# A change to a kernel

A Trainium2 kernel in raw Bass. Each change is traced through the code before it is run; then its result is given, and at the end why.

## The inputs

From the reference program:

~~~python
D_MODEL = 1024
BATCH = 1
SEQ = 256
DEPTH = 1
DEC_BATCH = 1
DEC_SEQ = 1024
PAST_LEN = 128
D_MIX = D_MODEL
POOL_WIDTH = D_MIX // 2
POOL_WINDOWS = (2, 4, 8, 16)
POOL_GROUP = POOL_WIDTH // len(POOL_WINDOWS)
MLSTM_WIDTH = D_MIX - POOL_WIDTH
MLSTM_HEADS = 4
MLSTM_HEAD_DIM = MLSTM_WIDTH // MLSTM_HEADS
CHUNK = 128
N_GATE_COLS = 4 * MLSTM_HEADS
OFF_POOL = 0
OFF_Q = OFF_POOL + POOL_WIDTH
OFF_K = OFF_Q + MLSTM_WIDTH
OFF_V = OFF_K + MLSTM_WIDTH
OFF_O = OFF_V + MLSTM_WIDTH
OFF_G = OFF_O + MLSTM_WIDTH
P_IN = OFF_G + N_GATE_COLS
N_GROUPS = 4
EXPERTS_PER_GROUP = 8
N_EXPERTS = N_GROUPS * EXPERTS_PER_GROUP
TOP_K_INNER = 2
D_EXPERT = D_MODEL // 2
MOE_BLOCK = 128
EPS = 1e-6
kernel_name = "hymba_pool_mlstm_hmoe_encoder"
_drawn_inputs = setup_inputs
def setup_inputs(seed: int = 0) -> dict:
    key = jax.random.key(seed)
    ks = jax.random.split(key, 20)
    f32 = jnp.float32
    nrm = lambda k, shape, s: jax.random.normal(k, shape, f32) * s
    H = MLSTM_HEADS
    i_bias = nrm(ks[6], (DEPTH, 2 * H), 0.1)
    f_bias = jnp.tile(jnp.linspace(3.0, 6.0, H, dtype=f32), 2)[None, :] + nrm(ks[7], (DEPTH, 2 * H), 0.1)
    return {
        "x_prompt": nrm(ks[0], (BATCH, SEQ, D_MODEL), 1.0),
        "x_sample": nrm(ks[1], (DEC_BATCH, DEC_SEQ, D_MODEL), 1.0),
        "norm1_g": 1.0 + nrm(ks[2], (DEPTH, D_MODEL), 0.05),
        "w_in": nrm(ks[3], (DEPTH, D_MODEL, P_IN), D_MODEL ** -0.5),
        "pool_w": nrm(ks[4], (DEPTH, len(POOL_WINDOWS), POOL_GROUP, POOL_GROUP), POOL_GROUP ** -0.5),
        "pool_scale": 1.0 + nrm(ks[5], (DEPTH, POOL_WIDTH), 0.1),
        "gate_b": jnp.concatenate([i_bias, f_bias], axis=-1),
        "head_norm_g": 1.0 + nrm(ks[8], (DEPTH, MLSTM_WIDTH), 0.05),
        "w_out": nrm(ks[9], (DEPTH, D_MIX, D_MODEL), D_MIX ** -0.5),
        "norm2_g": 1.0 + nrm(ks[10], (DEPTH, D_MODEL), 0.05),
        "router_group_w": nrm(ks[11], (DEPTH, D_MODEL, N_GROUPS), D_MODEL ** -0.5),
        "router_group_b": nrm(ks[12], (DEPTH, N_GROUPS), 0.01),
        "router_expert_w": nrm(ks[13], (DEPTH, D_MODEL, N_GROUPS, EXPERTS_PER_GROUP), D_MODEL ** -0.5),
        "router_expert_b": nrm(ks[14], (DEPTH, N_GROUPS, EXPERTS_PER_GROUP), 0.01),
        "expert_w_gate": nrm(ks[15], (DEPTH, N_EXPERTS, D_MODEL, D_EXPERT), D_MODEL ** -0.5),
        "expert_w_up": nrm(ks[16], (DEPTH, N_EXPERTS, D_MODEL, D_EXPERT), D_MODEL ** -0.5),
        "expert_w_down": nrm(ks[17], (DEPTH, N_EXPERTS, D_EXPERT, D_MODEL), D_EXPERT ** -0.5),
        "final_norm_g": 1.0 + nrm(ks[18], (D_MODEL,), 0.05),
    }
def setup_inputs(seed=0):
    import zlib
    import numpy as np
    out = dict(_drawn_inputs(seed))
    spreads = {}
    factors = {'router_group_b': 3.399, 'router_expert_b': 3.554}
    for name, (base, spread) in spreads.items():
        noise = np.random.default_rng([zlib.crc32(name.encode()), seed]).standard_normal(out[name].shape)
        drawn = base * np.exp(spread * noise) if base else spread * noise
        out[name] = __import__('jax').numpy.asarray(drawn.astype(out[name].dtype))
    for name, factor in factors.items():
        out[name] = (out[name] * factor).astype(out[name].dtype)
    return out
~~~

## The kernel

This version passes the check below. Parts that the changes do not touch are left out, as marked.

~~~python
from contextlib import ExitStack
import numpy as np
import concourse.bass as bass
from concourse import mybir
F32 = mybir.dt.float32
F32R = mybir.dt.float32r
BF16 = mybir.dt.bfloat16
I32 = mybir.dt.int32
ALU = mybir.AluOpType
ACT = mybir.ActivationFunctionType
AX = mybir.AxisListType
P = 128
KB = 1024
EPS = 1e-6
MASKED = -1e30
def build(nc, x_prompt, x_sample, norm1_g, w_in, pool_w, pool_scale, gate_b, head_norm_g, w_out,
# ... lines 17 to 20 left out
    T = S0 + S1
    NT = T // P
    C0 = S0 // P
    KD = D // P
    NG = pool_w.shape[1]
    WINDOWS = (2, 4, 8, 16)
    H = head_norm_g.shape[1] // P
    PW, MW = NG * P, H * P
    GR = router_group_w.shape[2]
    EPG = router_expert_w.shape[3]
    E = GR * EPG
    F = expert_w_gate.shape[3]
    KF = F // P
    NL = GR + E
    CAP = T
    SEGS = [(0, 512), (512, 512), (1024, 256)]
    assert (NT, KD, NG, H, KF, E) == (10, 8, 4, 4, 4, 32) and D == 1024
    xn2_dram = nc.dram_tensor("xn2_scratch", (T, D), F32).ap()
    y_dram = nc.dram_tensor("expert_rows", (2 * T + P, D), F32).ap()
    list_dram = nc.dram_tensor("row_lists", (E * CAP, 1), I32).ap()
    pooled_dram = nc.dram_tensor("pooledT", (PW, T), F32).ap()
    ogate_dram = nc.dram_tensor("ogateT", (MW, T), F32).ap()
# ... lines 43 to 48 left out
    def const(name, shape, dt=F32):
        size = int(np.prod(shape[1:])) * (2 if dt == BF16 else 4)
        off = top[0]
        top[0] += (size + 31) // 32 * 32
        return at(name, off, shape, dt)
    ident = const("ident", [P, P])
    identb = const("identb", [P, P], BF16)
    maskb = const("maskb", [P, 2, P], BF16)
    laterb = const("laterb", [P, P], BF16)
    onesb = const("onesb", [P, P], BF16)
    zero_row = const("zero_row", [64, P])
    edge = const("edge", [P, NG, 16])
    wpool = const("wpool", [P, NG, P])
    pscale = const("pscale", [P, NG])
    hgain = const("hgain", [P, H])
    gbias = const("gbias", [64, 2])
    rw = const("rw", [P, KD, NL])
    rbias = const("rbias", [P, NL])
    ramp_i = const("ramp_i", [P, EPG + E], I32)
    ramp = const("ramp", [P, EPG])
    ebase = const("ebase", [P, E])
    rowval = const("rowval", [P, 2, NT], I32)
    epsc = const("epsc", [P, 1])
    onec = const("onec", [P, 1])
    cols = const("cols", [P, NT, 3, 8])
    decay = const("decay", [P, 8, NT])
# ... lines 75 to 82 stand in the diff
    mlast = const("mlast", [64, NT])
    rgs = const("rgs", [P, NT, GR])
    rd21 = const("rd21", [P, NT])
    wts = const("wts", [P, 4, NT])
    chosen = const("chosen", [P, NT, E], BF16)
    half_steps = const("half_steps", [1, 4], I32)
    R0 = (top[0] + 63) // 64 * 64
    X0 = R0
    xT_hi = at("xT_hi", X0, [P, KD, T], F32R)
    xT_lo = at("xT_lo", X0 + 40 * KB, [P, KD, T], F32R)
# ... lines 93 to 97 left out
    qT = at("qT", Q0, [P, H, T], F32)
    kT = at("kT", Q0 + 20 * KB, [P, H, T], F32)
    v = at("v", Q0 + 40 * KB, [P, NT, H, P + 1], F32)
# ... lines 101 to 110 left out
    g_i, g_f, g_e, g_b, g_m = (at(n, A0 + 5 * KB * i, [64, T], F32)
                               for i, n in enumerate(("g_i", "g_f", "g_e", "g_b", "g_m")))
    V0 = Q0 + 40 * KB + 4 * NT * H * (P + 1)
# ... lines 114 to 118 left out
    state = at("state", X0 + 72 * KB, [P, 2, H, P + 1], F32)
# ... lines 120 to 137 left out
    og = at("og", X0 + 76 * KB, [P, 2, H, P], F32)
# ... lines 139 to 166 left out
    psum = nc.alloc_psum_tensor("psum", [P, 8, 512], F32)
# ... lines 168 to 170 left out
    with ctx:
        ctx.enter_context(nc.allow_non_contiguous_dma(reason="one word to a partition"))
        def sem(name):
            return ctx.enter_context(nc.semaphore(name))
        consts_in, g1_in, list_set = sem("consts_in"), sem("g1_in"), sem("list_set")
        x_load = [sem(f"x_load{i}") for i in range(3)]
        w_load = [sem(f"w_load{i}") for i in range(2)]
        ev_out = [sem(f"ev_out{i}") for i in range(4)]
        pool_step, consts_done, bias_zero, edges_done, gate_slot_zero = (
            sem(n) for n in ("pool_step", "consts_done", "bias_zero", "edges_done", "gate_slot_zero"))
        sq_done, root_done, xn_done, xt_ready, xhi_done, xlo_done = (
            sem(n) for n in ("sq_done", "root_done", "xn_done", "xt_ready", "xhi_done", "xlo_done"))
# ... lines 183 to 191 stand in the diff
        wohi_done, wolo_done = sem("wohi_done"), sem("wolo_done")
        c_in = [sem(f"c_in{i}") for i in range(2)]
        g2_in = sem("g2_in")
        xc_in = [sem(f"xc_in{i}") for i in range(2)]
        hsum_done, hss_done, hroot_done, hrecip_done, hn_done, hT_ready, mixf_done, mixhi_done, mixlo_done = (
            sem(n) for n in ("hsum_done", "hss_done", "hroot_done", "hrecip_done", "hn_done", "hT_ready", "mixf_done",
                             "mixhi_done", "mixlo_done"))
        out_ready, x1_done, x1root_done, xn2_done, xn2T_ready, xn2T_done, logits_ready, logits_taken = (
            sem(n) for n in ("out_ready", "x1_done", "x1root_done", "xn2_done", "xn2T_ready", "xn2T_done", "logits_ready",
# ... lines 201 to 220 left out
        U, G, O, K, Q, VV = 0, NG, NG + 1, NG + 1 + H, NG + 1 + 2 * H, NG + 1 + 3 * H
        NSL = VV + H
        COL = {U: 0, Q: PW, K: PW + MW, VV: PW + 2 * MW, O: PW + 3 * MW}
# ... lines 224 to 227 left out
        for first, count, kind in ((U, NG, "u"), (G, 1, "g"), (O, H, "o"), (K, H, "k"), (Q, H, "q")):
            for s in range(len(SEGS)):
                proj += [(kind, first + c, s) for c in range(count)]
                if kind == "o" and s < 2:
# ... lines 232 to 234 left out
        def act_results(n):
            return sum(kind in "ukq" for kind, _, _ in proj[:n])
# ... lines 237 to 249 left out
        for n, (kind, m, s) in enumerate(proj):
            if kind == "o":
# ... lines 252 to 286 left out
        def _(sp):
            def slice_in(m):
                if m >= 2:
                    sp.wait_ge(wlo_done, m - 1)
                if m == G:
                    sp.wait_ge(gate_slot_zero, 1)
                    for blk in range(4):
                        c = GATES + H * blk
                        sp.dma_start(w_st[:, m % 2, :, 32 * blk:32 * blk + H],
                                     w_in[0, :, c:c + H].rearrange("(p k) n -> p k n", k=KD)).then_inc(w_load[m % 2], 16)
# ... lines 297 to 303 left out
            for dst, src in (
# ... lines 305 to 309 left out
                (rbias[:, 0:GR], router_group_b[0:1, :].broadcast_to([P, GR])),
                (rbias[:, GR:NL], router_expert_b[0:1].rearrange("a g e -> a (g e)").broadcast_to([P, E])),
# ... lines 312 to 314 left out
            for d in range(2):
                for kind in range(2):
                    c = kind * 2 * H + d * H
                    sp.dma_start(gbias[32 * d:32 * d + H, kind:kind + 1],
                                 gate_b[0:1, c:c + H].rearrange("a h -> h a")).then_inc(consts_in, 16)
# ... lines 320 to 332 left out
            sp.dma_start(g2_b[:, :], norm2_g[0:1, :].broadcast_to([P, D])).then_inc(g2_in, 16)
# ... lines 334 to 371 left out
            last = 2 * n_half - 1
            for c in range(4):
                down_in(last_piece(last, c), last, c)
            sp.wait_ge(y_out, 32 * n_half)
            sp.dma_start(gf_b[:, :], final_norm_g.rearrange("(a d) -> a d", a=1).broadcast_to([P, D])).then_inc(gf_in, 16)
            for t in range(NT):
                for k in range(2):
                    sp.dma_start(f_y[:, t, k, :], y_dram[k * T + t * P:k * T + (t + 1) * P, :]).then_inc(f_in[t], 16)
# ... lines 380 to 384 left out
        def _(pool):
# ... lines 386 to 389 left out
            for t in range(3):
                x_in_tile(t)
                if t == 0:
                    pool.dma_start(g1_b[:, :], norm1_g[0:1, :].broadcast_to([P, D])).then_inc(g1_in, 16)
            pool.memset(gbias[:, :], 0.0).then_inc(bias_zero, 1)
            pool.memset(ident[:, :], 0.0).then_inc(pool_step, 1)
            pool.memset(epsc[:, :], EPS).then_inc(consts_done, 1)
            pool.memset(onec[:, :], 1.0).then_inc(consts_done, 1)
            pool.wait_ge(pool_step, 1)
            pool.affine_select(out=ident[:, :], in_=ident[:, :], compare_op=ALU.not_equal, fill=1.0, base=0,
                               pattern=[[-1, P]], channel_multiplier=1).then_inc(consts_done, 1)
            for t in range(3, NT):
                x_in_tile(t)
            pool.memset(zero_row[:, :], 0.0).then_inc(consts_done, 1)
            pool.memset(onesb[:, :], 1.0).then_inc(consts_done, 1)
# ... lines 405 to 408 left out
            pool.affine_select(out=identb[:, :], in_=identb[:, :], compare_op=ALU.not_equal, fill=1.0, base=0,
                               pattern=[[-1, P]], channel_multiplier=1).then_inc(consts_done, 1)
            for d, sign in enumerate((1, -1)):
                pool.affine_select(out=maskb[:, d, :], in_=maskb[:, d, :], compare_op=ALU.is_ge, fill=MASKED, base=0,
                                   pattern=[[sign, P]], channel_multiplier=-sign).then_inc(consts_done, 1)
            pool.affine_select(out=laterb[:, :], in_=laterb[:, :], compare_op=ALU.is_ge, fill=0.0, base=-1,
                               pattern=[[1, P]], channel_multiplier=-1).then_inc(consts_done, 1)
# ... lines 416 to 420 left out
            pool.iota(rowval[:, :, :], pattern=[[T, 2], [P, NT]], base=0, channel_multiplier=1).then_inc(consts_done, 1)
            pool.iota(sentinel[:, :], pattern=[[0, E * CAP // 80 // P], [1, P]], base=2 * T,
# ... lines 423 to 426 left out
            pool.tensor_copy(ramp[:, :], ramp_i[:, 0:EPG]).then_inc(consts_done, 1)
            pool.tensor_copy(ebase[:, :], ramp_i[:, EPG:EPG + E]).then_inc(consts_done, 1)
            pool.dma_start(list_dram.rearrange("(q n) a -> q (n a)", q=80), sentinel[:, :]).then_inc(list_set, 16)
            for i, (kind, c, s) in enumerate(ring):
                a, n = SEGS[s]
                dram = ogate_dram if kind == "o" else pooled_dram
# ... lines 433 to 435 left out
            for t in order:
                pool.wait_ge(h_done, complete_after(t))
                pool.tensor_tensor(h_fb[:, 0, t, :], h_fb[:, 0, t, :], h_fb[:, 1, t, :], ALU.add).then_inc(hsum_done, 1)
# ... lines 439 to 485 left out
                list_in(2 * j + 2, 0)
                rows_in(2 * j + 2, 0)
                rows_out(2 * j - 1, 1)
            rows_out(2 * n_half - 2, 0)
            rows_out(2 * n_half - 1, 1)
        @block.tensor
        def _(pe):
            def product3(out, a, b, start, stop):
                (a_hi, a_lo), (b_hi, b_lo) = a, b
# ... lines 495 to 502 stand in the diff
                    pe.wait_ge(xlo_done, t - 1)
                for k in range(KD):
                    last = pe.transpose(psum[:, 4 + 2 * (t % 2) + k // 4, (k % 4) * P:(k % 4 + 1) * P],
                                        xn[:, t % 2, k:D:KD], ident[:, :])
                last.then_inc(xt_ready, 1)
            pe.wait_ge(consts_done, 3)
            for t in range(4):
                x_transposes(t)
            def mix_pooled(g):
                pe.wait_ge(pooled, g + 1)
                for s in range(len(SEGS)):
# ... lines 514 to 519 left out
                    for col, seq, m in parts:
                        first = pos[seq] + a + col - (S0 if seq else 0)
                        last = pe.matmul(out[:, col:col + m], wpool[:, g, :], u_ext[:, g, first:first + m],
                                         start=True, stop=True)
                    last.then_inc(mixer_ready, 1)
            pe.wait_ge(consts_in, 16 * 11)
            for n, (kind, m, s) in enumerate(proj):
# ... lines 527 to 530 left out
                for k in range(KD):
                    last = product3(psum[:, n % 4, 0:length], (w_hi[:, m % 4, k, :], w_lo[:, m % 4, k, :]),
                                    (xT_hi[:, k, a:a + length], xT_lo[:, k, a:a + length]), k == 0, k == KD - 1)
                last.then_inc(proj_ready, 1)
                if n < NT - 4:
                    x_transposes(4 + n)
                for g in mixer_after.get(n, ()):
                    mix_pooled(g)
                if kind == "o" and n + 1 < NPROJ and proj[n + 1][0] == "k":
                    pe.wait_ge(ev_full, place["a", NG - 1, 2] + 1)
                    pe.wait_ge(rows_ready, 1)
                    for c in range(NT):
                        for kind, row in enumerate((g_m, g_i, g_b)):
                            o = (c % 3) * 108 + kind * 36
                            last = pe.transpose(psum[:, 4 + c // 3, o:o + 36], row[0:36, c * P:(c + 1) * P],
# ... lines 546 to 552 stand in the diff
                n = NPROJ + t
                if t == 0:
                    pe.wait_ge(wlo_done, NSL)
                bank_free(pe, n)
                for k in range(KD):
                    tok = slice(t * P, (t + 1) * P)
                    last = product3(psum[:, n % 4, :], (xT_hi[:, k, tok], xT_lo[:, k, tok]),
                                    (w_hi[:, :, k, :], w_lo[:, :, k, :]), k == 0, k == KD - 1)
                last.then_inc(proj_ready, 1)
            def unit_scores(n):
                step, pair, d, ck = unit(n)
                tok = slice(ck * P, (ck + 1) * P)
                heads = (2 * pair, 2 * pair + 1)
                if n >= 2:
                    pe.wait_ge(qi_done, n - 1)
                for hh_, h in enumerate(heads):
                    pe.transpose(psum[:, 4 * d, hh_ * P:(hh_ + 1) * P], kT[:, h, tok], ident[:, :])
                for hh_, h in enumerate(heads):
                    last = pe.matmul(psum[:, 4 * d, (2 + hh_) * P:(3 + hh_) * P], kT[:, h, tok], qT[:, h, tok],
                                     start=True, stop=True)
                last.then_inc(kq_ready, 1)
# ... lines 574 to 583 stand in the diff
                heads = (2 * pair, 2 * pair + 1)
                pe.wait_ge(qi_done, n + 1)
                if n >= 2:
                    pe.wait_ge(h_done, n - 1)
                    pe.wait_ge(state_done, n - 1)
                for hh_, h in enumerate(heads):
                    out = psum[:, 4 * d + 2, hh_ * (P + 1):(hh_ + 1) * (P + 1)]
                    pe.matmul(out, qi[:, d, hh_, :], state[:, d, h, :], start=True, stop=False)
                    last = pe.matmul(out, sT[:, d, hh_, :], v[:, ck, h, :], start=False, stop=True)
                if carries(step):
                    for hh_, h in enumerate(heads):
                        last = pe.matmul(psum[:, 4 * d + 3, hh_ * (P + 1):(hh_ + 1) * (P + 1)], uk[:, d, hh_, :],
                                         v[:, ck, h, :], start=True, stop=True)
                last.then_inc(kv_ready, 1)
            pe.wait_ge(v_took, NT)
            pe.wait_ge(v_ones, 1)
            pe.wait_ge(state_zero, 1)
            pe.wait_ge(cols_done, 1)
# ... lines 602 to 606 left out
            def h_transposes(i):
# ... lines 608 to 610 left out
                for k in range(H):
                    last = pe.transpose(psum[:, 4, k * P:(k + 1) * P], h_fb[:, 0, order[i], k * P:(k + 1) * P],
                                        ident[:, :])
                last.then_inc(hT_ready, 1)
            def out_rows(t, half):
# ... lines 616 to 619 left out
                for k in range(KD):
                    c = slice(half * 512, (half + 1) * 512)
                    last = product3(psum[:, 2 * (t % 2) + half, :], (mix_hi[:, t % 2, k, :], mix_lo[:, t % 2, k, :]),
                                    (wo_hi[:, k, c], wo_lo[:, k, c]), k == 0, k == KD - 1)
                if half == 1:
                    last.then_inc(out_ready, 1)
            def xn2_transposes(t):
# ... lines 627 to 629 left out
                for k in range(KD):
                    last = pe.transpose(psum[:, 5 + k // 4, (k % 4) * P:(k % 4 + 1) * P], xn2[:, t % 2, k:D:KD],
                                        ident[:, :])
                last.then_inc(xn2T_ready, 1)
            def router(t, ranks_read):
# ... lines 635 to 639 left out
                for k in range(KD):
                    last = pe.matmul(psum[:, 7, 0:NL], xn2T[:, k, :], rw[:, k, :], start=(k == 0), stop=(k == KD - 1))
                last.then_inc(logits_ready, 1)
# ... lines 643 to 650 left out
            pe.wait_ge(consts_done, N_CONST)
# ... lines 652 to 670 left out
            for t in range(NT):
                last = pe.matmul(psum[:, 7, 128:128 + E], onesb[:, :], chosen[:, t, :], start=(t == 0), stop=(t == NT - 1))
            last.then_inc(count_ready, 1)
            def ex_transposes(i, b):
                pe.wait_ge(gx_load[b], slot_loads(i, b))
                wait(pe, exlo_done, i)
                for k in range(KD):
                    last = pe.transpose(psum[:, 2 + k // 4, (k % 4) * P:(k % 4 + 1) * P], gx[:, b, k:D:KD], ident[:, :])
                last.then_inc(ext_ready, 1)
            def gate_up(i, b):
                pe.wait_ge(exlo_done, i + 1)
                wait(pe, h_ready, i)
                for c in range(8):
                    number, _, r, _ = gu_piece(i, c)
                    pe.wait_ge(elo_done, number + 1)
                    for kk in range(2):
                        k = 2 * (c // 2) + kk
                        last = product3(psum[:, c % 2, :], (ex_hi[:, b, k, :], ex_lo[:, b, k, :]),
                                        (e_hi[:, r, kk, :], e_lo[:, r, kk, :]), k == 0, k == KD - 1)
                    last.then_inc(piece_used, 1)
            def down(piece, i):
# ... lines 692 to 694 left out
                for c in range(4):
                    number, _, r, _ = piece(c)
                    pe.wait_ge(elo_done, number + 1)
                    for half in range(2):
                        last = product3(psum[:, 4 + half, :], (ht_hi[:, c, :], ht_lo[:, c, :]),
                                        (e_hi[:, r, half, :], e_lo[:, r, half, :]), c == 0, c == 3)
                    last.then_inc(piece_used, 1)
            def h_turn(i):
                pe.wait_ge(h_ready, i + 1)
                for k in range(KF):
                    last = pe.transpose(psum[:, 6, k * P:(k + 1) * P], hh[:, k:F:KF], ident[:, :])
                last.then_inc(ht_ready, 1)
# ... lines 707 to 723 left out
        def _(act):
            steps = [0]
            def link(ins):
                steps[0] += 1
                ins.then_inc(act_step, 1)
                act.wait_ge(act_step, steps[0])
            def w_part(m):
# ... lines 731 to 733 left out
                act.activation(w_hi[:, m % 4, :, :], w_st[:, m % 2, :, :], ACT.Copy).then_inc(whi_done, 1)
            def x_part(t):
                act.wait_ge(xt_ready, t + 1)
                b = 4 + 2 * (t % 2)
                for half in range(2):
                    ins = act.activation(xT_hi[:, 4 * half:4 * half + 4, t * P:(t + 1) * P],
                                         psum[:, b + half, :].rearrange("p (k n) -> p k n", k=4), ACT.Copy)
# ... lines 741 to 744 left out
            def take(n):
                kind, m, s = proj[n]
                a, length = SEGS[s]
                src = psum[:, n % 4, 0:length]
                if kind != "g":
                    act.wait_ge(proj_ready, n + 1)
                if kind == "u":
                    act.wait_ge(pads_zero, 1)
                    parts = [(0, pos[0], S0), (S0, pos[1], length - S0)] if s == 0 else [(0, pos[1] + a - S0, length)]
                    for col, first, w in parts:
                        ins = act.activation(u_ext[:, m, first:first + w], src[:, col:col + w], ACT.Copy)
                    ins.then_inc(act_took, 1)
                elif kind == "o":
                    i = place["o", m - O, s]
                    ring_slot(i)
                    act.activation(ev[:, i % 4, 0:length], src, ACT.Sigmoid).then_inc(ev_full, 1)
# ... lines 761 to 767 stand in the diff
                    act.activation(qT[:, m - Q, a:a + length], src, ACT.Copy).then_inc(act_took, 1)
                if s == len(SEGS) - 1 and m + 4 < NSL:
                    w_part(m + 4)
                if kind == "o" and m == O + 1 and s == 0:
                    act.wait_ge(g_abs, 1)
                    act.activation(g_e[:, :], g_e[:, :], ACT.Exp).then_inc(g_exp, 1)
                    act.wait_ge(g_exp, 1)
                    act.activation(g_e[:, :], g_e[:, :], ACT.Ln, bias=onec[0:64, :], scale=1.0).then_inc(g_ln, 1)
                for g in mixer_after.get(n, ()):
                    for s2 in range(len(SEGS)):
# ... lines 778 to 780 left out
                        act.activation(ev[:, i % 4, 0:SEGS[s2][1]], psum[:, 4 + (3 * g + s2) % 4, 0:SEGS[s2][1]],
                                       ACT.Copy, scale=pscale[:, g:g + 1]).then_inc(ev_full, 1)
            act.wait_ge(consts_done, 2)
# ... lines 784 to 800 left out
            act.wait_ge(turned, 1)
            act.wait_ge(dec_ready, 1)
            for b in range(4):
                cs = min(3, NT - 3 * b)
                for kind in range(3):
                    for d in range(2):
                        src = psum[:, 4 + b, 0:cs * 108].rearrange("p (c r) -> p c r", c=cs)
                        o = kind * 36 + 32 * d
                        act.activation(cols[:, 3 * b:3 * b + cs, kind, d * H:(d + 1) * H], src[:, :, o:o + H],
                                       ACT.Exp if kind else ACT.Copy)
            act.activation(decay[:, :, :], psum[:, 7, 256:256 + 2 * H * NT].rearrange("p (r c) -> p r c", r=2 * H),
                           ACT.Exp).then_inc(cols_done, 1)
            for t in range(NT):
                act.wait_ge(proj_ready, NPROJ + t + 1)
                src = psum[:, (NPROJ + t) % 4, :].rearrange("p (h n) -> p h n", h=H)
                if t == 0:
                    act.wait_ge(v_ones, 1)
                act.activation(v[:, t, 0:H - 1, 0:P], src[:, 1:H, :], ACT.Copy)
                act.activation(v[:, t, H - 1, 0:P], src[:, 0, :], ACT.Copy).then_inc(v_took, 1)
            for i in range(4):
                act.wait_ge(ev_out[i], 16 * len(ring[i::4]))
            act.wait_ge(cols_done, 1)
            def head_squares(i):
                t = order[i]
                act.wait_ge(hsum_done, i + 1)
                for h in range(H):
# ... lines 827 to 830 left out
            for n in range(NU):
# ... lines 832 to 838 left out
                for hh_ in range(2):
                    r = d * H + 2 * pair + hh_
                    ins = act.activation(uk[:, d, hh_, :], psum[:, 4 * d, hh_ * P:(hh_ + 1) * P], ACT.Copy,
# ... lines 842 to 846 left out
                for hh_ in range(2):
                    r = d * H + 2 * pair + hh_
                    ins = act.activation(wgt[:, d, hh_, :], psum[:, 4 * d + 1, hh_ * P:(hh_ + 1) * P], ACT.Exp,
                                         bias=cols[:, ck, 0, r:r + 1])
                ins.then_inc(wgt_done, 1)
                if n % 4 == 3 and step < KD:
                    i = step
                    act.wait_ge(wo_load[i % 2], 16 * (i // 2 + 1))
                    act.activation(wo_hi[:, i, :], w_st[:, i % 2, :, :].rearrange("p k n -> p (k n)"),
                                   ACT.Copy).then_inc(wohi_done, 1)
# ... lines 857 to 860 left out
            def norm_heads(i):
# ... lines 862 to 864 left out
                for h in range(H):
                    ins = act.activation(h_fb[:, 0, t, h * P:(h + 1) * P], h_fb[:, 0, t, h * P:(h + 1) * P], ACT.Copy,
                                         scale=hstat[:, 1, i, h:h + 1])
                ins.then_inc(hn_done, 1)
            def mix_hi_part(i):
# ... lines 870 to 872 left out
                act.activation(mix_hi[:, i % 2, :, :], mixf[:, i % 2, :, :], ACT.Copy).then_inc(mixhi_done, 1)
# ... lines 874 to 880 left out
            def xn2T_part(i):
# ... lines 882 to 884 left out
                for half in range(2):
                    ins = act.activation(xn2T[:, 4 * half:4 * half + 4, :],
                                         psum[:, 5 + half, :].rearrange("p (k n) -> p k n", k=4), ACT.Copy)
# ... lines 888 to 908 left out
            act.activation(rgs[:, :, :], rgs[:, :, :], ACT.Exp)
            act.activation(rd21[:, :], rd21[:, :], ACT.Exp).then_inc(wexp_done, 1)
            def hi_part(piece):
# ... lines 912 to 914 left out
                act.activation(e_hi[:, r, :, :], e_st[:, slot, :, :], ACT.Copy).then_inc(ehi_done, 1)
            def ex_hi_part(i, b):
                act.wait_ge(ext_ready, i + 1)
                for half in range(2):
                    ins = act.activation(ex_hi[:, b, 4 * half:4 * half + 4, :],
                                         psum[:, 2 + half, :].rearrange("p (k n) -> p k n", k=4), ACT.Copy)
                ins.then_inc(exhi_done, 1)
            def ht_hi_part(i):
                act.wait_ge(ht_ready, i + 1)
                act.activation(ht_hi[:, :, :], psum[:, 6, :].rearrange("p (k n) -> p k n", k=KF),
                               ACT.Copy).then_inc(hthi_done, 1)
            def y_half(i, b, whole):
                act.wait_ge(piece_used, whole)
                act.activation(yo[:, b, 0:512], psum[:, 4, :], ACT.Copy).then_inc(y_left, 1)
# ... lines 929 to 974 left out
        def _(dve):
            steps = [0]
            def link(ins):
                steps[0] += 1
                ins.then_inc(dve_step, 1)
                dve.wait_ge(dve_step, steps[0])
            def w_part(m):
                dve.wait_ge(whi_done, m + 1)
                dve.tensor_tensor(w_lo[:, m % 4, :, :], w_st[:, m % 2, :, :], w_hi[:, m % 4, :, :].bitcast(F32),
                                  ALU.subtract).then_inc(wlo_done, 1)
# ... lines 985 to 987 left out
            def x_part(t):
                dve.wait_ge(xhi_done, t + 1)
                b = 4 + 2 * (t % 2)
                for half in range(2):
                    k = slice(4 * half, 4 * half + 4)
                    ins = dve.tensor_tensor(xT_lo[:, k, t * P:(t + 1) * P],
                                            psum[:, b + half, :].rearrange("p (k n) -> p k n", k=4),
                                            xT_hi[:, k, t * P:(t + 1) * P].bitcast(F32), ALU.subtract)
# ... lines 996 to 1000 left out
            for t in range(NT):
# ... lines 1002 to 1005 left out
                dve.scalar_tensor_tensor(out=xn[:, t % 2, :], in0=x_in[:, t % 3, :], scalar=stat[:, 1, t:t + 1],
                                         in1=g1_b[:, :], op0=ALU.mult, op1=ALU.mult).then_inc(xn_done, 1)
# ... lines 1008 to 1012 left out
            def pool_group(g):
# ... lines 1014 to 1017 left out
                link(dve.tensor_tensor(ps_a[:, 1:PADW], src[:, 0:PADW - 1], src[:, 1:PADW], ALU.add))
                lo, hi, cur = 1, PADW, 0
                while 2 * r < w:
                    lo, hi = lo + r, hi - r
                    link(dve.tensor_tensor(bufs[1 - cur][:, lo:hi], bufs[cur][:, lo - r:hi - r],
                                           bufs[cur][:, lo + r:hi + r], ALU.add))
                    cur, r = 1 - cur, 2 * r
                sums = bufs[cur]
                for seq, length in enumerate((S0, S1)):
                    for c, e in ((pos[seq], 0), (pos[seq] + length - 8, 8)):
                        ins = dve.tensor_tensor(sums[:, c:c + 8], sums[:, c:c + 8], edge[:, g, e:e + 8], ALU.mult)
                link(ins)
                for seq, length in enumerate((S0, S1)):
                    a = pos[seq]
                    ins = dve.scalar_tensor_tensor(out=u_ext[:, g, a:a + length], in0=sums[:, a:a + length],
                                                   scalar=1.0 / w, in1=u_ext[:, g, a:a + length],
                                                   op0=ALU.mult, op1=ALU.subtract)
                ins.then_inc(pooled, 1)
            def by_direction(fn):
                fn(slice(0, 32), slice(0, T), slice(0, T))
                ins = None
                for a, b in ((0, S0), (S0, T)):
                    rev = slice(b - 1, a - 1 if a else None, -1)
                    ins = fn(slice(32, 64), slice(a, b), rev)
                return ins
            def turn(dst, src):
                return by_direction(lambda r, o, i: dve.tensor_copy(dst[r, o], src[r, i]))
# ... lines 1045 to 1048 left out
            def per_chunk(x):
                return x[:, :].unsqueeze(2).broadcast_to([64, NT, P])
            def chunked(x):
                return x[:, :].rearrange("p (c n) -> p c n", n=P)
            def gates_in(s, n):
# ... lines 1054 to 1057 left out
                dve.tensor_scalar(g_i[:, a:a + length], psum[0:64, n % 4, 0:length], gbias[:, 0:1], None, ALU.add)
                dve.tensor_scalar(g_f[:, a:a + length], psum[64:P, n % 4, 0:length], gbias[:, 1:2], None,
                                  ALU.add).then_inc(gates_took, 1)
            def gate_rows():
                dve.wait_ge(g_ln, 1)
                link(dve.scalar_tensor_tensor(out=g_f[:, :], in0=g_f[:, :], scalar=0.0, in1=g_e[:, :],
                                              op0=ALU.min, op1=ALU.subtract))
                turn(g_b, g_f)
                link(turn(g_e, g_i))
                for c in range(NT):
                    ins = dve.tensor_tensor_scan(g_f[:, c * P:(c + 1) * P], g_b[:, c * P:(c + 1) * P],
                                                 zero_row[:, :], 0.0, ALU.add, ALU.add)
                link(ins)
                dve.tensor_tensor(g_e[:, :], g_e[:, :], g_f[:, :], ALU.subtract)
                dve.memset(mprev[:, :], 0.0)
                link(dve.memset(g_b[:, :], 0.0))
                b_end, move = ends(g_f), starts(g_b)
                dve.tensor_copy(move[:, 1:C0], b_end[:, 0:C0 - 1])
                link(dve.tensor_copy(move[:, C0 + 1:NT], b_end[:, C0:NT - 1]))
                for a, b in ((0, S0), (S0, T)):
                    ins = dve.tensor_tensor_scan(g_m[:, a:b], g_b[:, a:b], g_e[:, a:b], 0.0, ALU.add, ALU.max)
                link(ins)
                m_end = ends(g_m)
# ... lines 1081 to 1088 stand in the diff
                link(dve.tensor_tensor(chunked(g_f), chunked(g_e), per_chunk(mlast), ALU.subtract))
                link(turn(g_m, g_e))
                link(turn(g_e, g_i))
                link(turn(g_i, g_b))
                turn(g_b, g_f)
                dve.tensor_tensor(mlast[:, :], mprev[:, :], mlast[:, :], ALU.subtract).then_inc(rows_ready, 1)
            for n, (kind, m, s) in enumerate(proj):
                if kind == "g":
                    gates_in(s, n)
                if s == len(SEGS) - 1 and m + 4 < NSL:
                    w_part(m + 4)
                if kind == "g" and s == len(SEGS) - 1:
                    dve.wait_ge(gates_took, 3)
                    dve.scalar_tensor_tensor(out=g_e[:, :], in0=g_f[:, :], scalar=-1.0, in1=g_f[:, :],
                                             op0=ALU.mult, op1=ALU.min).then_inc(g_abs, 1)
                    dve.wait_ge(edges_done, N_EDGE)
                    pool_group(0)
                    pool_group(1)
# ... lines 1107 to 1112 stand in the diff
            dve.memset(state[:, :, :, :], 0.0).then_inc(state_zero, 1)
            def pair_of(x):
                return x[:, 0:2 * (P + 1)].rearrange("p (h n) -> p h n", h=2)
            def weighted(n):
                step, pair, d, ck = unit(n)
                tok = slice(ck * P, (ck + 1) * P)
                dve.wait_ge(wgt_done, n + 1)
                if n >= 2:
                    dve.wait_ge(kv_ready, n - 1)
                dve.tensor_tensor(sT[:, d, :, :], psum[:, 4 * d, 2 * P:4 * P].rearrange("p (h n) -> p h n", h=2),
                                  wgt[:, d, :, :], ALU.mult).then_inc(s_done, 1)
                dve.tensor_tensor(qi[:, d, :, :], qT[:, 2 * pair:2 * pair + 2, tok],
                                  psum[:, 4 * d + 1, 2 * P:4 * P].rearrange("p (h n) -> p h n", h=2),
                                  ALU.mult).then_inc(qi_done, 1)
            def heads_out(n):
                step, pair, d, ck = unit(n)
                r = d * H + 2 * pair
# ... lines 1130 to 1133 left out
                link(dve.scalar_tensor_tensor(out=dn[:, d, :], in0=num[:, :, P], scalar=-1.0,
                                              in1=dn[:, d, :], op0=ALU.mult, op1=ALU.max))
                dve.reciprocal(rdn[:, d, :], dn[:, d, :]).then_inc(rdn_done, 1)
                if carries(step):
                    for hh_ in range(2):
                        ins = dve.scalar_tensor_tensor(
                            out=state[:, d, 2 * pair + hh_, :], in0=state[:, d, 2 * pair + hh_, :],
                            scalar=decay[:, r + hh_, step:step + 1],
                            in1=psum[:, 4 * d + 3, hh_ * (P + 1):(hh_ + 1) * (P + 1)], op0=ALU.mult, op1=ALU.add)
# ... lines 1143 to 1146 left out
                dve.tensor_tensor(h_fb[:, d, ck, 2 * pair * P:(2 * pair + 2) * P].rearrange("p (h n) -> p h n", h=2),
                                  num[:, :, 0:P], rdn[:, d, :].unsqueeze(2).broadcast_to([P, 2, P]),
                                  ALU.mult).then_inc(h_done, 1)
            dve.wait_ge(cols_done, 1)
            for n in range(NU + 1):
# ... lines 1152 to 1155 left out
                if n % 4 == 0 and 1 <= n // 4 <= KD:
                    i = n // 4 - 1
                    dve.wait_ge(wohi_done, i + 1)
                    dve.tensor_tensor(wo_lo[:, i, :], w_st[:, i % 2, :, :].rearrange("p k n -> p (k n)"),
                                      wo_hi[:, i, :].bitcast(F32), ALU.subtract).then_inc(wolo_done, 1)
            def mix(i):
# ... lines 1162 to 1164 left out
                for k in range(H):
                    ins = dve.scalar_tensor_tensor(out=mixf[:, b, NG + k, :], in0=psum[:, 4, k * P:(k + 1) * P],
                                                   scalar=hgain[:, k:k + 1], in1=og[:, b, k, :],
                                                   op0=ALU.mult, op1=ALU.mult)
                ins.then_inc(mixf_done, 1)
            def mix_lo_part(i):
                b = i % 2
                dve.wait_ge(mixhi_done, i + 1)
                dve.tensor_tensor(mix_lo[:, b, :, :], mixf[:, b, :, :], mix_hi[:, b, :, :].bitcast(F32),
                                  ALU.subtract).then_inc(mixlo_done, 1)
            def residual(i):
# ... lines 1176 to 1179 left out
                dve.tensor_tensor(x1_t, x1_t, two(2 * b), ALU.add).then_inc(x1_done, 1)
            def second_norm(i):
# ... lines 1182 to 1189 left out
                dve.scalar_tensor_tensor(out=xn2[:, b, :], in0=x1[:, t, :], scalar=stat[:, 3, i:i + 1],
                                         in1=g2_b[:, :], op0=ALU.mult, op1=ALU.mult).then_inc(xn2_done, 1)
# ... lines 1192 to 1197 left out
            def first_max(values, n, top, key, one_hot):
                link(dve.tensor_reduce(top, values, AX.X, ALU.max))
                link(dve.scalar_tensor_tensor(out=eq[:, 0:n], in0=values, scalar=top, in1=ramp[:, EPG - n:EPG],
                                              op0=ALU.is_ge, op1=ALU.mult))
                link(dve.tensor_reduce(key, eq[:, 0:n], AX.X, ALU.max))
                link(dve.tensor_scalar(one_hot, ramp[:, EPG - n:EPG], key, None, ALU.is_equal))
            def route(t):
                dve.wait_ge(logits_ready, t + 1)
                wait(dve, chosen_done, t)
                dve.tensor_tensor(rt[:, 16:16 + NL], psum[:, 7, 0:NL], rbias[:, :], ALU.add).then_inc(logits_taken, 1)
                dve.wait_ge(logits_taken, t + 1)
                first_max(lg, GR, gtop, gr, oh_g)
                dve.tensor_scalar(rgs[:, order[t], :], lg, gtop, None, ALU.subtract)
                by_group = emask.rearrange("p (g e) -> p g e", g=GR)
                link(dve.tensor_tensor(by_group, el.rearrange("p (g e) -> p g e", g=GR),
                                       oh_g.unsqueeze(2).broadcast_to([P, GR, EPG]), ALU.mult))
                link(dve.tensor_reduce(esel, emask.rearrange("p (g e) -> p e g", g=GR), AX.X, ALU.add))
                first_max(esel, EPG, etop, er, oh_e[:, 0:EPG])
                link(dve.scalar_tensor_tensor(out=esel2, in0=oh_e[:, 0:EPG], scalar=MASKED, in1=esel,
                                              op0=ALU.mult, op1=ALU.add))
                first_max(esel2, EPG, etop2, er, oh_e[:, EPG:2 * EPG])
                dve.tensor_tensor(rd21[:, order[t]:order[t] + 1], etop2, etop, ALU.subtract)
                for k in range(2):
                    ins = dve.tensor_tensor(both[:, k * E:(k + 1) * E].rearrange("p (g e) -> p g e", g=GR),
                                            oh_g.unsqueeze(2).broadcast_to([P, GR, EPG]),
                                            oh_e[:, k * EPG:(k + 1) * EPG].unsqueeze(1).broadcast_to([P, GR, EPG]),
                                            ALU.mult)
                link(ins)
                dve.tensor_tensor(chosen[:, t, :], both[:, 0:E], both[:, E:2 * E], ALU.add).then_inc(chosen_done, 1)
            def list_rows(t):
                dve.wait_ge(rank_ready, t + 1)
                wait(dve, slots_done, t)
                link(dve.tensor_tensor(rank, psum[:, 7, 64:64 + E], ebase[:, :], ALU.add))
                link(dve.tensor_tensor(prod.rearrange("p (k e) -> p k e", k=2), both.rearrange("p (k e) -> p k e", k=2),
                                       rank.unsqueeze(1).broadcast_to([P, 2, E]), ALU.mult))
                link(dve.tensor_reduce(slot_f, prod.rearrange("p (k e) -> p k e", k=2), AX.X, ALU.add))
# ... lines 1234 to 1237 left out
            dve.wait_ge(consts_done, N_CONST)
# ... lines 1239 to 1258 left out
            link(dve.tensor_scalar(half_steps[0:1, 1:2], rt[0:1, 330:331], -1.0, None, ALU.add))
# ... lines 1260 to 1263 left out
            dve.tensor_scalar(wts[:, 1, :], rd21[:, :], 1.0, None, ALU.add)
            link(dve.tensor_reduce(wts[:, 0, :], rgs[:, :, :], AX.X, ALU.add))
            link(dve.tensor_tensor(wts[:, 2, :], wts[:, 0, :], wts[:, 1, :], ALU.mult))
            link(dve.reciprocal(wts[:, 0, :], wts[:, 2, :]))
            link(dve.tensor_tensor(wts[:, 1, :], wts[:, 0, :], rd21[:, :], ALU.mult))
            def lo_part(piece):
                number, slot, r, _ = piece
                dve.wait_ge(ehi_done, number + 1)
                dve.tensor_tensor(e_lo[:, r, :, :], e_st[:, slot, :, :], e_hi[:, r, :, :].bitcast(F32),
                                  ALU.subtract).then_inc(elo_done, 1)
            def ex_lo_part(i, b):
                dve.wait_ge(exhi_done, i + 1)
                for half in range(2):
                    k = slice(4 * half, 4 * half + 4)
                    ins = dve.tensor_tensor(ex_lo[:, b, k, :], psum[:, 2 + half, :].rearrange("p (k n) -> p k n", k=4),
                                            ex_hi[:, b, k, :].bitcast(F32), ALU.subtract)
                ins.then_inc(exlo_done, 1)
            def ht_lo_part(i):
                dve.wait_ge(hthi_done, i + 1)
                dve.tensor_tensor(ht_lo[:, :, :], psum[:, 6, :].rearrange("p (k n) -> p k n", k=KF),
                                  ht_hi[:, :, :].bitcast(F32), ALU.subtract).then_inc(htlo_done, 1)
            def source_rows(i, b):
# ... lines 1286 to 1289 left out
                dve.tensor_scalar(row_f[:, 1:2], row_f[:, 0:1], float(T), float(T), ALU.is_ge, ALU.mult).then_inc(row_step, 1)
                dve.wait_ge(row_step, 3 * i + 2)
                dve.tensor_tensor(row_f[:, 2:3], row_f[:, 0:1], row_f[:, 1:2], ALU.subtract).then_inc(row_step, 1)
                dve.wait_ge(row_step, 3 * i + 3)
                dve.tensor_scalar(row_g[:, b:b + 1], row_f[:, 2:3], float(T - 1), None, ALU.min).then_inc(row_done, 1)
# ... lines 1295 to 1300 left out
            def hidden(i):
                dve.wait_ge(sg_done, i + 1)
                wait(dve, ht_ready, i)
                dve.tensor_tensor(hh[:, :], psum[:, 1, :], sg[:, :], ALU.mult).then_inc(h_ready, 1)
# ... lines 1305 to 1344 left out
            def final_sum(t):
                dve.wait_ge(f_in[t], 32)
                link(dve.scalar_tensor_tensor(out=x1[:, t, :], in0=f_y[:, t, 0, :], scalar=wts[:, 0, t:t + 1],
                                              in1=x1[:, t, :], op0=ALU.mult, op1=ALU.add))
                dve.scalar_tensor_tensor(out=x1[:, t, :], in0=f_y[:, t, 1, :], scalar=wts[:, 1, t:t + 1],
                                         in1=x1[:, t, :], op0=ALU.mult, op1=ALU.add).then_inc(f_sum, 1)
            def final_norm(t):
# ... lines 1352 to 1355 left out
                dve.scalar_tensor_tensor(out=x1[:, t, :], in0=x1[:, t, :], scalar=wts[:, 3, t:t + 1],
                                         in1=gf_b[:, :], op0=ALU.mult, op1=ALU.mult).then_inc(f_done, 1)
# ... lines 1358 to 1365 left out
def kernel(**inputs):
# ... lines 1367 to 1372 left out
    for name in _INS:
        a = _np.ascontiguousarray(inputs[name])
        arrays[f"in_{name}_dram"] = a
        args.append(nc.dram_tensor(f"in_{name}_dram", a.shape, _mybir.dt.from_np(a.dtype), kind="ExternalInput").ap())
    for i, name in enumerate(("x_prompt", "x_sample")):
        args.append(nc.dram_tensor(f"out_{i}_dram", inputs[name].shape, _mybir.dt.float32, kind="ExternalOutput").ap())
# ... lines 1379 to 1381 left out
~~~

## The check

Each version is built for the chip and then run in the instruction-level simulator with its race detector on. The run must end, and the outputs must be finite and agree with the reference within bounds. A version can fail by a data race, a semaphore race, a deadlock, NaN or inf, wrong values, a read of memory that it has not written, or a refusal by the build. The simulator fills memory that was never written with NaN and refuses most reads of bytes that still belong to an earlier tile.

## Change 1, to the kernel above

~~~diff
--- before.py
+++ after.py
@@ -75,8 +75,9 @@
     stat = const("stat", [P, 4, NT])
     hstat = const("hstat", [P, 2, NT, H])
     slot_i = const("slot_i", [P, NT, 2], I32)
-    tok_rows = const("tok_rows", [P, T])
-    negm, e_inter = tok_rows[0:64], tok_rows[64:P]
+    row_picks = const("row_picks", [P, 8], F32R)
+    e_inter = const("e_inter", [P, T], F32R)
+    negm = const("negm", [P, T], F32R)
     rt = at("rt", top[0] - 4 * T, [P, 512], F32)
     sentinel = at("sentinel", top[0] - 4 * T, [80, E * CAP // 80], I32)
     mprev = const("mprev", [64, NT])
@@ -183,9 +184,9 @@
         pads_zero, whi_done, wlo_done, proj_ready, act_took, gates_took, v_took = (
             sem(n) for n in ("pads_zero", "whi_done", "wlo_done", "proj_ready", "act_took", "gates_took", "v_took"))
         pooled, mixer_ready, ev_full = sem("pooled"), sem("mixer_ready"), sem("ev_full")
-        g_abs, g_exp, g_ln, rows_ready, turned, dec_ready, cols_done, v_ones, state_zero, e_inter_done = (
+        g_abs, g_exp, g_ln, rows_ready, turned, dec_ready, cols_done, v_ones, state_zero, e_inter_exp, e_inter_hi, e_inter_done = (
             sem(n) for n in ("g_abs", "g_exp", "g_ln", "rows_ready", "turned", "dec_ready", "cols_done", "v_ones",
-                             "state_zero", "e_inter_done"))
+                             "state_zero", "e_inter_exp", "e_inter_hi", "e_inter_done"))
         kq_ready, nm_ready, uk_done, wgt_done, s_done, qi_done, kv_ready, rdn_done, state_done, h_done = (
             sem(n) for n in ("kq_ready", "nm_ready", "uk_done", "wgt_done", "s_done", "qi_done", "kv_ready", "rdn_done", "state_done", "h_done"))
         wo_load = [sem(f"wo_load{i}") for i in range(2)]
@@ -495,8 +496,10 @@
                 pe.matmul(out, a_hi, b_hi, start=start, stop=False)
                 pe.matmul(out, a_hi, b_lo, start=False, stop=False)
                 return pe.matmul(out, a_lo, b_hi, start=False, stop=stop)
-            def picks(row):
-                return ident[:, row:row + 1].broadcast_to([P, P])
+            def picks(r):
+                return row_picks[:, r:r + 1].broadcast_to([P, P])
+            def one_row(row):
+                return ident[0:64, row:row + 1].broadcast_to([64, P])
             def x_transposes(t):
                 pe.wait_ge(xn_done, t + 1)
                 if t >= 2:
@@ -546,7 +549,7 @@
                                                 ident[0:36, 0:36])
                     last.then_inc(turned, 1)
                     for r in range(2 * H):
-                        last = pe.matmul(psum[:, 7, 256 + r * NT:256 + (r + 1) * NT], picks(32 * (r // H) + r % H)[0:64], mlast[:, :],
+                        last = pe.matmul(psum[:, 7, 256 + r * NT:256 + (r + 1) * NT], one_row(32 * (r // H) + r % H), mlast[:, :],
                                          start=True, stop=True)
                     last.then_inc(dec_ready, 1)
             for t in range(NT):
@@ -574,10 +577,10 @@
                 for hh_, h in enumerate(heads):
                     out = psum[:, 4 * d + 1, hh_ * P:(hh_ + 1) * P]
                     pe.matmul(out, identb[:, :], maskb[:, d, :], start=True, stop=False)
-                    pe.matmul(out, picks(32 * d + h), tok_rows[:, tok], start=False, stop=True)
+                    pe.matmul(out, picks(d * H + h), negm[:, tok], start=False, stop=True)
                 for hh_, h in enumerate(heads):
                     last = pe.matmul(psum[:, 4 * d + 1, (2 + hh_) * P:(3 + hh_) * P],
-                                     picks(64 + 32 * d + h), tok_rows[:, tok], start=True, stop=True)
+                                     picks(d * H + h), e_inter[:, tok], start=True, stop=True)
                 last.then_inc(nm_ready, 1)
             def unit_rows(n):
                 step, pair, d, ck = unit(n)
@@ -761,7 +764,9 @@
                 elif kind == "k":
                     if m == K and s == 0:
                         act.wait_ge(dec_ready, 1)
-                        act.activation(e_inter, g_e[:, :], ACT.Exp).then_inc(e_inter_done, 1)
+                        act.activation(g_e[:, :], g_e[:, :], ACT.Exp).then_inc(e_inter_exp, 1)
+                        act.wait_ge(e_inter_exp, 1)
+                        act.activation(e_inter[0:64, :], g_e[:, :], ACT.Copy).then_inc(e_inter_hi, 1)
                         act.wait_ge(e_inter_done, 1)
                     act.activation(kT[:, m - K, a:a + length], src, ACT.Copy, scale=float(P) ** -0.5).then_inc(act_took, 1)
                 elif kind == "q":
@@ -1081,8 +1086,15 @@
                 for a, b in ((0, C0), (C0, NT)):
                     dve.tensor_tensor(mprev[:, a + 1:b], m_end[:, a:b - 1], b_end[:, a:b - 1], ALU.add)
                 link(dve.tensor_copy(mlast[:, :], m_end))
+                dve.wait_ge(consts_done, 3)
                 dve.wait_ge(list_set, 16)
-                by_direction(lambda r, o, i: dve.tensor_scalar(negm[r, o], g_m[r, i], -1.0, None, ALU.mult))
+                link(by_direction(lambda r, o, i: dve.tensor_scalar(negm[r, o], g_m[r, i], -1.0, None, ALU.mult)))
+                by_direction(lambda r, o, i: dve.scalar_tensor_tensor(
+                    out=negm[64 + r.start:64 + r.stop, o], in0=g_m[r, i], scalar=-1.0, in1=negm[r, o].bitcast(F32),
+                    op0=ALU.mult, op1=ALU.subtract))
+                for d in range(2):
+                    dve.tensor_tensor(row_picks[:, d * H:(d + 1) * H], ident[:, 32 * d:32 * d + H],
+                                      ident[:, 64 + 32 * d:64 + 32 * d + H], ALU.add)
                 dve.tensor_tensor(chunked(g_i), per_chunk(mprev), chunked(g_m), ALU.subtract)
                 link(dve.scalar_tensor_tensor(out=g_b[:, :], in0=g_f[:, :], scalar=-1.0, in1=g_m[:, :],
                                               op0=ALU.mult, op1=ALU.subtract))
@@ -1107,6 +1119,9 @@
                     gate_rows()
                     pool_group(2)
                     pool_group(3)
+            dve.wait_ge(e_inter_hi, 1)
+            dve.tensor_tensor(e_inter[64:P, :], g_e[:, :], e_inter[0:64, :].bitcast(F32),
+                              ALU.subtract).then_inc(e_inter_done, 1)
             dve.wait_ge(e_inter_done, 1)
             dve.memset(v[:, :, :, P:P + 1], 1.0).then_inc(v_ones, 1)
             dve.wait_ge(proj_ready, NPROJ + NT)
~~~

### Trace

1. The diff, hunk by hunk.
 - Hunk 1: `tok_rows` [128, 1280] goes. `row_picks` [128, 8], `e_inter` [128, 1280] and `negm` [128, 1280], all F32R, come. `rt` and `sentinel` keep `top[0] - 4 * T`.
 - Hunk 2: new semaphores `e_inter_exp` and `e_inter_hi`.
 - Hunk 3: `picks(r)` reads `row_picks`; `one_row(row)` reads `ident[0:64]`.
 - Hunk 4: the decay matmuls into bank 7 use `one_row`.
 - Hunk 5: the unit matmuls into bank `4*d+1` use `negm` and `e_inter` with index `d*H+h`.
 - Hunk 6 (ScalarE): Exp in place on `g_e`, Copy into `e_inter[0:64]`, then the old wait on `e_inter_done`.
 - Hunk 7 (VectorE): wait on `consts_done` 3, `negm` high half, `negm` low half, `row_picks`.
 - Hunk 8 (VectorE): after the loop over `proj`, wait on `e_inter_hi`, write `e_inter[64:P]`, increment `e_inter_done`.

2. Hunk 1, aliasing. Does `rt` or `sentinel` now overlay something live? `negm` is the last const before them and takes 1280*4 = 5120 bytes, a multiple of 32, so `top[0] - 4*T` is exactly its start. `sentinel` is [80, 512] I32, 2048 bytes, inside it. Its DMA read ends before the first write of `negm`, through `dve.wait_ge(list_set, 16)`. Growth is 5120 + 32 bytes; the end of the regions after `R0` stands on omitted lines, so no total can be formed.

3. Hunks 3 and 4. `one_row(row)` is `ident[0:64, row:row+1]` broadcast to [64, 128]. The old form sliced the broadcast `[0:64]` from the same column, so bytes and shape agree. `mlast` is [64, 10], matching 64 contraction rows.

4. Hunk 7, selection. Column `d*H+h` of `row_picks` is `ident[:, 32d+h] + ident[:, 64+32d+h]`, hence 1 at partitions 32d+h and 64+32d+h. For d=1, h=3: column 7, rows 35 and 99. That adds the high row and the low row of one head, as the matmul over 128 partitions needs. The indices 0 to 7 fit the 8 columns.

5. Hunk 7, low half. Inputs are `g_m[r, i]` and `negm[r, o]`, both starting at partition 0 or both at 32; the output starts at 64 or 96. The two SBUF inputs share a quadrant, which is what the Trainium skill's Vector engine page asks. The value is -g_m minus the rounded high part: `op0=ALU.mult` by -1, then `op1=ALU.subtract`. Is the high half complete when read? `link(by_direction(...))` waits only on the last of three writes, but VectorE is a strict FIFO and these ops complete in turn, so the semaphore of the last covers the first two. All 128 partitions by 1280 columns of `negm` get written: rows 0-31 over `T`, rows 32-63 in two pieces 0-256 and 256-1280, and the same 64 higher.

6. Hunk 7, the new wait `dve.wait_ge(consts_done, 3)`. `row_picks` reads `ident`, which the third `consts_done` increment on Pool finishes; epsc and onec give the first two. PE waits for the same value. This is met early and adds no hang.

7. Hunk 5. Both operands of the selecting matmuls are F32R, and the bf16 pair `identb`, `maskb` still opens the accumulation. `negm` and `row_picks` are written before `rows_ready`, which PE awaits before the turn of the gate rows. `e_inter` low rows precede `v_ones` in VectorE's queue, and PE waits `v_ones` before the units. The `ident` and `tok_rows` uses left over on printed lines are none.

8. Hunk 6, ScalarE alone. At the first k entry, `m == K and s == 0`, it waits `dec_ready` 1, does Exp on `g_e`, waits `e_inter_exp` 1, copies to the high half and increments `e_inter_hi`. Then `act.wait_ge(e_inter_done, 1)`. Before the change that increment was ScalarE's own Exp. Now the only increment is in hunk 8, on VectorE. So ScalarE blocks until VectorE reaches hunk 8. Where does VectorE stand by then?

9. Hunk 8's position. The line `dve.wait_ge(e_inter_hi, 1)` has the indent of `for n, (kind, m, s) in enumerate(proj):`, so it follows the whole loop. That loop holds, for every slot, `if s == len(SEGS) - 1 and m + 4 < NSL: w_part(m + 4)`, and VectorE's `w_part(m)` begins with `dve.wait_ge(whi_done, m + 1)`.

10. The numbers. NG = H = 4: U=0, G=4, O=5, K=9, Q=13, VV=17, NSL=21. Each kind is laid out segment by segment, so k is (9..12, s=0), (9..12, s=1), (9..12, s=2), then q for 13..16.
 - First trip, m=0, s=2: VectorE runs `w_part(4)`, needing `whi_done` 5; ScalarE gives it in `take` of (u, 0, 2).
 - Middle, m=8 (o, s=2): VectorE `w_part(12)` needs 13; ScalarE's `take` of (o, 8, 2) gives it, before any k entry.
 - m=9 (k, s=2): VectorE `w_part(13)` needs 14. ScalarE issues `w_part(13)` in `take` of (k, 9, 2), after its activation.
 - Last, m=16 (q, s=2): VectorE `w_part(20)` needs 21.

11. Could ScalarE have issued `w_part(13)` earlier? In `take` the call is `w_part(m + 4)` under `s == len(SEGS) - 1`, so it comes from m=9 at s=2, eight entries after (k, 9, 0). The initial parts are on omitted lines; the `m + 4` stepping starting from m=0 leaves 0 to 3 for them. `w_hi[:, m % 4]` slot 13 % 4 = 1 is slot 9 % 4, whose weights PE still needs for k at s=0, 1 and 2, so an earlier load would overwrite them. At (k, 9, 0) `whi_done` therefore stands at 13.

12. The cycle. ScalarE is in `take` of (k, 9, 0), at `act.wait_ge(e_inter_done, 1)`. The increment sits behind VectorE's `w_part(13)`, waiting for `whi_done` 14. That increment sits behind ScalarE's blocked wait in the same program. Neither is conditional on timing: both queues run in program order. PE soon stops as well, its banks not being drained. Nothing else increments either semaphore on a printed line.

13. Remaining places. The two new semaphores each have one increment and one waiting engine, with no reset. VectorE's low half reads `g_e` after `e_inter_hi`, which follows the Exp, and its inputs `g_e[:, :]` and `e_inter[0:64]` both start at partition 0. These would be sound if reached.

14. Weighing. The operand shapes, the selector, the F32R pairs and the order around `negm` hold on the printed lines. The circular wait between `e_inter_done` and `whi_done` 14 occurs on every schedule, before any output is written. An unseen space limit is the only earlier threat and has no support in the printed lines. The forecast is that the run stops with ScalarE and VectorE waiting on each other.

Verdict before the run: it deadlocks (chance of passing: 3 in 100).

### Result

The version deadlocked.

~~~text
DeadlockException: Deadlock detected!
simulate(): machine quiescent with 70 timeline(s) still parked — deadlock:
  core 0 I-191: parked on SemWait { wait: SyncWait { sync_type: semaphore, id: 125, ant_name: Some("wlo_done"), wait_mode: sem_ge_imm, wait_value: Some(14), wait_reg: None }, receive_overhead_ns: 0 }
  core 0 I-1942: parked on SemWait { wait: SyncWait { sync_type: semaphore, id: 127, ant_name: Some("act_took"), wait_mode: sem_ge_imm, wait_value: Some(13), wait_reg: None }, receive_overhead_ns: 29 }
~~~

## Trying a fix

Step 12 found this fault. The wait for `wlo_done` 14 is `sp`'s in `slice_in(15)`. The wait for `act_took` 13 is likely `pe`'s for a bank: twelve u results precede the blocked first k. The other parked timelines are not shown.

~~~diff
--- before.py
+++ after.py
@@ -1106,4 +1106,8 @@
                 dve.tensor_tensor(mlast[:, :], mprev[:, :], mlast[:, :], ALU.subtract).then_inc(rows_ready, 1)
             for n, (kind, m, s) in enumerate(proj):
+                if kind == "k" and m == K and s == 0:
+                    dve.wait_ge(e_inter_hi, 1)
+                    dve.tensor_tensor(e_inter[64:P, :], g_e[:, :], e_inter[0:64, :].bitcast(F32),
+                                      ALU.subtract).then_inc(e_inter_done, 1)
                 if kind == "g":
                     gates_in(s, n)
@@ -1120,7 +1124,4 @@
                     pool_group(2)
                     pool_group(3)
-            dve.wait_ge(e_inter_hi, 1)
-            dve.tensor_tensor(e_inter[64:P, :], g_e[:, :], e_inter[0:64, :].bitcast(F32),
-                              ALU.subtract).then_inc(e_inter_done, 1)
             dve.wait_ge(e_inter_done, 1)
             dve.memset(v[:, :, :, P:P + 1], 1.0).then_inc(v_ones, 1)
~~~

VectorE now raises `e_inter_done` after `w_part(12)` and before `w_part(13)`. Its wait on `e_inter_hi` needs only ScalarE's earlier parts and `dec_ready`, which follows `rows_ready`, so no cycle remains there. The wait before `kT` stays and keeps `g_e` readable should their bytes overlap. The remaining risk is a race on left-out overlays or a rounding error of the F32R pairs that the deadlock hid. Neither has support in the printed lines. Chance of passing: 88 in 100.

The patched version passed the check.

The patched version passes, so the cycle is cured and no later fault shows in the simulator; it was not run on a chip. It adds no order beyond need: `w_part(13)` waits for a later ScalarE result anyway. The forecast's claim that the wait "needs only ScalarE's earlier parts and `dec_ready`" is false: `take` also waits for `proj_ready` at `n + 1`. PE can supply that without a further VectorE result. The `act_took` reading guessed at the left-out bank wait.

## Why change 1 failed

An engine runs its program in order, so an increment behind its own blocked wait cannot come. ScalarE's increment of `whi_done` to 14 stood behind its wait for `e_inter_done`, and VectorE's increment of `e_inter_done` stood behind its wait for `whi_done` 14. Before the change ScalarE's own Exp raised `e_inter_done`, ahead of ScalarE's wait in the same program, so VectorE's place in the `proj` loop did not matter. A chip would hang too, since the cycle lies in program order and not in timing; chip not run.

The trace in hindsight. The forecast was right, and by the real cause: steps 8 to 12, with step 10's count of `whi_done` deciding.

One false statement. Step 7: "The `ident` and `tok_rows` uses left over on printed lines are none" holds for `tok_rows`, but `ident` still serves `one_row`, the `row_picks` sums and many `pe.transpose` calls.

Step 11 placed the first four weight parts by inference from `m + 4`, since those lines are left out; the parked `wlo_done` 14 agrees with it. Step 14's doubt about space is settled for the build, as this version reached the simulator. The patched version's pass supports steps 2 to 6, the rest of step 7 and step 13, in the simulator only.

To carry over. When a semaphore's increment moves from the waiting engine to another engine's program, list every wait in front of the new increment and check that none needs, directly or through another engine, something the first engine issues after its own wait.
